# A change to a kernel

A Trainium2 kernel in Tile. Each change is traced through the code before it is run; then its result is given, and at the end why.

## The inputs

From the reference program:

~~~python
D_MODEL = 1024
BATCH = 1
SEQ = 512
DEPTH = 2
GRID_W = 64
CTX_LEN = 256
HEAD_DIM = 64
D_MIX = D_MODEL
RWKV_WIDTH = D_MIX // 4
RWKV_HEADS = RWKV_WIDTH // HEAD_DIM
RWKV_LORA_W = 64
RWKV_LORA_A = 64
RWKV_LORA_G = 128
RWKV_IN = 3 * RWKV_WIDTH + RWKV_LORA_W + RWKV_LORA_A + RWKV_LORA_G
RWKV_SPLITS = (RWKV_WIDTH, 2 * RWKV_WIDTH, 3 * RWKV_WIDTH, 3 * RWKV_WIDTH + RWKV_LORA_W, 3 * RWKV_WIDTH + RWKV_LORA_W + RWKV_LORA_A)
CONV_W = 3
GN_EPS = 64e-5
S5_WIDTH = D_MIX // 4
S5_CH = 16
S5_GROUPS = S5_WIDTH // S5_CH
S5_STATE = 64
ATT_WIDTH = D_MIX - RWKV_WIDTH - S5_WIDTH
ATT_HEADS = ATT_WIDTH // HEAD_DIM
ATT_KV_HEADS = 2
ATT_GQ = ATT_HEADS // ATT_KV_HEADS
WINDOW = 128
ATT_BLOCK = 128
ROPE_BASE = 10000.0
IN_SPLITS = (RWKV_IN, RWKV_IN + S5_WIDTH, RWKV_IN + S5_WIDTH + ATT_WIDTH, RWKV_IN + S5_WIDTH + ATT_WIDTH + ATT_KV_HEADS * HEAD_DIM)
D_IN = IN_SPLITS[-1] + ATT_KV_HEADS * HEAD_DIM
N_GROUPS = 4
EXPERTS_PER_GROUP = 8
TOP_K_EXPERT = 2
N_MOD = 6
~~~

The reference program's inputs, by name, type and shape:

~~~text
x: float32 [1, 512, 1024]
c: float32 [1, 1024]
ctx: float32 [1, 256, 1024]
c_ctx: float32 [1024]
w_mod: float32 [2, 1024, 6144]
b_mod: float32 [2, 6144]
w_in: float32 [2, 1024, 2048]
rwkv_conv: float32 [2, 3, 1024]
rwkv_w0: float32 [2, 2, 256]
rwkv_w2: float32 [2, 2, 64, 256]
rwkv_a0: float32 [2, 2, 256]
rwkv_a2: float32 [2, 2, 64, 256]
rwkv_g2: float32 [2, 128, 256]
rwkv_k_k: float32 [2, 256]
rwkv_k_a: float32 [2, 256]
rwkv_r_k: float32 [2, 4, 64]
rwkv_gn_w: float32 [2, 256]
rwkv_gn_b: float32 [2, 256]
s5_lam_re: float32 [2, 2, 16, 64]
s5_lam_im: float32 [2, 2, 16, 64]
s5_log_dt: float32 [2, 2, 16]
s5_b_re: float32 [2, 16, 64, 16]
s5_b_im: float32 [2, 16, 64, 16]
s5_c_re: float32 [2, 16, 16, 64]
s5_c_im: float32 [2, 16, 16, 64]
s5_d: float32 [2, 256]
s5_glu_w: float32 [2, 256, 256]
s5_glu_b: float32 [2, 256]
attn_sink: float32 [2, 8]
w_out: float32 [2, 1024, 1024]
ln1_g: float32 [2, 1024]
ln1_b: float32 [2, 1024]
ln2_g: float32 [2, 1024]
ln2_b: float32 [2, 1024]
router_group_w: float32 [2, 1024, 4]
router_group_b: float32 [2, 4]
router_expert_w: float32 [2, 1024, 32]
router_expert_b: float32 [2, 32]
expert_w_gate: float32 [2, 32, 1024, 512]
expert_w_up: float32 [2, 32, 1024, 512]
expert_w_down: float32 [2, 32, 512, 1024]
~~~

## The kernel

This version passes the check below. Parts that the changes do not touch are left out, as marked.

~~~python
import itertools
import math
from contextlib import ExitStack
import numpy as np
import concourse.bass as bass
import concourse.tile as tile
from concourse import mybir
from concourse.masks import make_identity
F32 = mybir.dt.float32
BF = mybir.dt.bfloat16
I32 = mybir.dt.int32
F32R = mybir.dt.float32r
# ... lines 13 to 17 left out
D = 1024
CT, LT = 256, 512
T = CT + LT
# ... lines 21 to 25 left out
class K:
    def __init__(self, tc, a):
        self.tc, self.nc, self.a = tc, tc.nc, a
        self.dr = {}
        self.stream = ('m', 8)
    def dram(self, name, shape, dt=F32):
        if name not in self.dr:
            self.dr[name] = self.nc.dram_tensor(name, shape, dt).ap()
        return self.dr[name]
    def bank(self):
        return self.ps.tile([128, 512], F32, name='b_' + self.stream[0], tag='b_' + self.stream[0], bufs=self.stream[1])
    def pool(self, name, st, **kw):
        return st.enter_context(self.tc.tile_pool(name=name, bufs=1, **kw))
# ... lines 39 to 42 left out
def row(ap):
    return ap.rearrange("(o n) -> o n", o=1)
# ... lines 45 to 62 left out
def mod_c(k):
    nc = k.nc
    cc = k.cp.tile([128, 8, 32], F32, name='cc')
    nc.vector.memset(cc, 0.0)
    t = k.cp.tile([128, 2, 8], F32, name='ct')
# ... lines 68 to 71 left out
    pm = k.cp.tile([128, 4, 32], F32, name='pm')
    nc.gpsimd.iota(pm, pattern=[[-32, 4], [-1, 32]], base=0, channel_multiplier=1, allow_small_or_imprecise_dtypes=True)
    nc.vector.tensor_scalar(pm, pm, 0.0, None, op0=ALU.is_equal)
    k.sel = k.cp.tile([128, 2], F32, name='sel')
    nc.vector.tensor_reduce(k.sel, pm[:, :, 0:2].rearrange("p g s -> p s g"), axis=AX.X, op=ALU.add)
    k.cols = []
    for l in range(2):
        bc = k.cp.tile([128, 16], F32, name='bmc%d' % l)
        nc.scalar.dma_start(bc, k.a['b_mod'][l, 0:2048].rearrange("(j p) -> p j", p=128))
        k.cols.append((k.cp.tile([128, 2, 8, 2], F32, name='cols%d' % l), bc))
def mod_unit(k, l, mp, c0, n, bufs=2):
# ... lines 83 to 86 left out
    p, p2 = b[:, 0:n], b[:, n:]
    for kk in range(8):
        g = kk % 4
        nc.tensor.matmul(p[32 * g:32 * g + 32, :], k.cc[:, kk, :], wt[:, kk, :], start=kk < 4, stop=kk >= 4, tile_position=(0, 32 * g))
    r = mp.tile([128, n], F32, name='mres', bufs=bufs)
    nc.scalar.copy(r, p)
    v = c0 // 1024
    if n == 512:
        p2 = k.bank()
    if v < 2:
        cols, bc = k.cols[l]
        j0, m = c0 // 128, n // 128
        for j in range(m):
            nc.tensor.matmul(p2[:, 2 * j:2 * j + 2], r[:, 128 * j:128 * j + 128], k.sel, start=True, stop=True)
        nc.vector.scalar_tensor_tensor(cols[:, v, j0 % 8:j0 % 8 + m, :], p2[:, 0:2 * m].rearrange("p (j s) -> p j s", s=2), float(v),
                                       bc[:, j0:j0 + m, None].to_broadcast([128, m, 2]), op0=ALU.add, op1=ALU.add)
        return
    nc.tensor.matmul(p2[0:2, 0:n], k.sel, r, start=True, stop=True)
    b = mp.tile([2, n], F32, name='bmr', bufs=bufs)
    nc.scalar.dma_start(b, row(k.a['b_mod'][l, c0:c0 + n]).to_broadcast([2, n]))
    o = mp.tile([2, n], F32, name='mrow', bufs=bufs)
    nc.vector.scalar_tensor_tensor(o, p2[0:2, 0:n], 1.0 if v == 4 else 0.0, b, op0=ALU.add, op1=ALU.add)
    nc.scalar.dma_start(k.dram('modrow%d' % l, [2, 4, 1024])[:, v - 2, c0 % 1024:c0 % 1024 + n], o)
def x_tile(k, l, xT, i, x):
# ... lines 111 to 113 left out
    for h in range(2):
# ... lines 115 to 117 left out
        for j in range(4):
# ... lines 119 to 122 left out
            else:
                nc.scalar.activation(o, p[:, 128 * j:128 * j + 128], AF.Identity, bias=cols[:, 0, kk, q:q + 1], scale=cols[:, 1, kk, q:q + 1])
def proj(k, l, pp, xT, sink, tiles):
# ... lines 126 to 128 left out
    wt, at = None, None
    for m in tiles:
        if at != m // 4:
            at = m // 4
            if (l, at) in k.win:
                wt = k.win[l, at]
            else:
                wt = k.win[l, at] = pp.tile([128, 8, 512], F32, name='win', bufs=2)
                nc.sync.dma_start(wt, w[:, :, at * 512:at * 512 + 512])
# ... lines 138 to 145 left out
def rwkv_consts(k):
    nc, c = k.nc, k.cp
    k.cum, k.msk = [], []
    for d in range(2):
# ... lines 150 to 155 left out
        s = c.tile([128, 2, 64], F32, name='msk%d' % d)
        st = ALU.is_gt if d == 0 else ALU.is_lt
        for h in range(2):
            r = slice(64 * h, 64 * h + 64)
            nc.vector.tensor_scalar(s[r, 0, :], k.jp[r, r], 0.0, None, op0=st)
            nc.vector.tensor_scalar(s[r, 1, :], k.jp[r, r], 0.0, None, op0=op)
        k.msk.append(s)
    k.blk = c.tile([128, 2], F32, name='blk')
    nc.vector.memset(k.blk, 0.0)
    for h in range(2):
        nc.vector.memset(k.blk[64 * h:64 * h + 64, h:h + 1], -EM05)
    k.hpm = c.tile([128, 2], F32, name='hpm')
    nc.vector.memset(k.hpm, 0.0)
    for h in range(2):
# ... lines 170 to 189 stand in the diff
    for j in range(3):
        k.nc.scalar.dma_start(cv[:, :, j], k.a['rwkv_conv'][l, j].rearrange("(m p) -> p m", p=128))
    return cv
def conv_sink(k, P, cv, cvd, m, s, p, n):
    nc = k.nc
    c0 = SEGS[s][0]
    o = P.tile([128, 512], F32, name='cvs', bufs=3)
    nc.scalar.activation(o[:, :n], p[:, :n], AF.Copy, scale=cv[:, m, 1:2])
    nc.vector.scalar_tensor_tensor(o[:, 1:n], p[:, 0:n - 1], cv[:, m, 0:1], o[:, 1:n], op0=ALU.mult, op1=ALU.add)
    nc.vector.scalar_tensor_tensor(o[:, 0:n - 1], p[:, 1:n], cv[:, m, 2:3], o[:, 0:n - 1], op0=ALU.mult, op1=ALU.add)
    to_tiles(k, cvd, m, c0, n, o)
# ... lines 201 to 229 stand in the diff
        if out:
            GL[i] = P.tile([128, 128], F32, name='gl%d' % i)
            A.activation(GL[i], Cv[:, 7, :], AF.Tanh, scale=0.5)
# ... lines 233 to 247 stand in the diff
        o = slice(128 * m0, 512)
        A.copy(rk[:, o], p[:, o])
        r, kt = rk[:, 0:256], rk[:, 256:512]
        p = k.bank()
        for m in range(2):
            tr(k, p[:, m * 128:m * 128 + 128], Cv[:, 4 + m, :])
        VT[i] = P.tile([128, 256], F32, name='vt%d' % i)
        A.copy(VT[i], p[:, 0:256])
        kk = Q.tile([128, 256], F32, name='kk', bufs=2)
        sq = Q.tile([128, 256], F32, name='sq', bufs=1)
        G.tensor_tensor(kk, kt, pb['k_k'], op=ALU.mult)
        G.tensor_tensor(sq, kk, kk, op=ALU.mult)
        ss = Q.tile([128, 4], F32, name='ss', bufs=2)
        V.tensor_reduce(ss, sq.rearrange("p (h n) -> p h n", h=4), axis=AX.X, op=ALU.add)
# ... lines 262 to 265 left out
        for d in range(2):
            nc.tensor.matmul(c[:, 256 * d:256 * d + 256], k.cum[d], sg[:, 256 * d:256 * d + 256], start=True, stop=True)
        pg = k.bank()
        for d in range(2):
            for q in range(2):
                j = d * 2 + q
                nc.tensor.matmul(pg[:, 2 * j:2 * j + 2], sg[:, 256 * d + 128 * q:256 * d + 128 * q + 128], k.blk, start=True, stop=True)
        gc = P.tile([128, 8], F32, name='gc%d' % i)
        A.activation(gc, pg[:, 0:8], AF.Exp)
# ... lines 275 to 292 stand in the diff
            ks = Q.tile([128, 256], F32, name='ks', tag='sq', bufs=1)
            G.tensor_tensor(ks, kd[:, 0], kd[:, 1], op=ALU.add)
            G.tensor_tensor(ks, ks, pb['r_k'], op=ALU.mult)
            G.tensor_tensor(ks, ks, r, op=ALU.mult)
            bon[i] = P.tile([128, 4], F32, name='b4_%d' % i)
            V.tensor_reduce(bon[i], ks.rearrange("p (h n) -> p h n", h=4), axis=AX.X, op=ALU.add)
            V.tensor_tensor(rh, rh, r[:, None, :].to_broadcast([128, 2, 256]), op=ALU.mult)
        kh, bt = kd, av
# ... lines 301 to 352 stand in the diff
        G.memset(Bm, 0.0)
# ... lines 354 to 361 stand in the diff
            G.memset(x.rearrange("p i t -> p (i t)")[:, r0:32 * n:33], 1.0)
        for j in range(31, 0, -1):
            w = 32 - j
            x = Xh[:, j - R:j - R + 1, j:32] if j >= R else Xl[:, j:j + 1, j:32]
            for eng, t, y, r0, r1 in ((V, tm, Xh, R, j), (G, tl, Xl, 0, min(j, R))):
                n = r1 - r0
                if n > 0:
                    eng.tensor_tensor(t[:, 0:n, j:32], Bm[:, r0:r1, j:j + 1].to_broadcast([112, n, w]), x.to_broadcast([112, n, w]), op=ALU.mult)
                    eng.tensor_tensor(y[:, 0:n, j:32], y[:, 0:n, j:32], t[:, 0:n, j:32], op=ALU.subtract)
        V.tensor_copy(tm[:, :, R:32], Xh.rearrange("p i t -> p t i"))
        G.tensor_copy(tm[:, :, 0:R], Xl.rearrange("p i t -> p t i"))
        for q in range(2):
            f, v = slice(24 * q, 24 * q + 24), slice(64 + 24 * q, 88 + 24 * q)
            nc.sync.dma_start(dblk(inv_o, s0, q)[:, 0:R], Xl[f])
            nc.sync.dma_start(dblk(inv_o, s0, q)[:, R:32], Xh[f])
            nc.scalar.dma_start(dblk(inv_o, s0 + 24, q), tm[v])
# ... lines 378 to 452 stand in the diff
                nc.tensor.matmul(p3[64 * hp:64 * hp + 64, 64 * q:64 * q + 64], kb[:, 64 * h:64 * h + 64], vu[:, 64 * h:64 * h + 64],
                                 start=True, stop=True)
                yield
            gc, gm = GM[i]
            t = Q.tile([128, 2, 64], F32, name='st%d' % d, bufs=2)
            pv = p3[:, 0:128].rearrange("p (q v) -> p q v", q=2)
            if n:
                V.tensor_tensor(t, pv, S0[1], op=ALU.add)
            else:
                V.tensor_copy(t, pv)
            yield
            sb = Q.tile([128, 2, 2, 64], F32, name='sb%d' % d, bufs=2)
            g = gm.rearrange("p (e q c) h -> p e q c h", e=2, q=2)[:, d, :, cp, :]
            V.tensor_tensor(sb, t[:, :, None, :].to_broadcast([128, 2, 2, 64]), g[:, :, :, None].to_broadcast([128, 2, 2, 64]), op=ALU.mult)
            sn = Q.tile([128, 2, 64], F32, name='sn%d' % d, bufs=2)
            g = gc.rearrange("p (e q c) -> p e q c", e=2, q=2)[:, d, :, cp]
            G.tensor_tensor(sn, t, g[:, :, None].to_broadcast([128, 2, 64]), op=ALU.mult)
            S[d] = (sb, sn)
# ... lines 471 to 485 stand in the diff
            Ytm[i] = P.tile([128, 256], F32, name='y', bufs=5)
        y = Ytm[i]
        if c in seen:
            V.tensor_tensor(y[own], p4[own, 0:256], y[own], op=ALU.add)
        else:
# ... lines 491 to 497 stand in the diff
        h4 = lambda z: z.rearrange("p (h n) -> p h n", h=4)
        for j, i in enumerate(tiles):
            y = Ytm[i]
            V.tensor_reduce(mv[:, j], h4(y), axis=AX.X, op=ALU.add)
            V.tensor_scalar(mv[:, j], mv[:, j], 1.0 / 64, None, op0=ALU.mult)
            V.tensor_tensor(h4(y), h4(y), mv[:, j, :, None].to_broadcast([128, 4, 64]), op=ALU.subtract)
            s2 = Q.tile([128, 256], F32, name='sq', bufs=1)
            G.tensor_tensor(s2, y, y, op=ALU.mult)
            V.tensor_reduce(vv[:, j], h4(s2), axis=AX.X, op=ALU.add)
        vf = vv.rearrange("p a h -> p (a h)")
        G.tensor_scalar(vf, vf, 1.0 / 64, 64e-5, op0=ALU.mult, op1=ALU.add)
        G.tensor_tensor(vf, vf, k.mh[:, 0:4 * n], op=ALU.pow)
        for j, i in enumerate(tiles):
            y = Ytm[i]
            V.tensor_tensor(h4(y), h4(y), vv[:, j, :, None].to_broadcast([128, 4, 64]), op=ALU.mult)
            G.tensor_tensor(y, y, pb['gn_w'], op=ALU.mult)
            G.tensor_tensor(y, y, pb['gn_b'], op=ALU.add)
            s2 = Q.tile([128, 256], F32, name='sq', bufs=1)
            V.tensor_tensor(h4(s2), h4(VT[i]), bon[i][:, :, None].to_broadcast([128, 4, 64]), op=ALU.mult)
            G.tensor_tensor(y, y, s2, op=ALU.add)
            p = k.bank()
            nc.tensor.matmul(p[:, 0:256], GL[i], g2, start=True, stop=True)
            V.tensor_tensor(y, y, p[:, 0:256], op=ALU.mult)
# ... lines 521 to 571 stand in the diff
    z = zp.tile([128, 3072], F32, name='zinv')
    nc.gpsimd.memset(z, 0.0)
    nc.sync.dma_start(k.dram('inv_out', [96, 64, 64]).rearrange("a i t -> (a i t)").rearrange("(p x) -> p x", p=128), z)
def rope_tables():
    f = np.float32
    inv = (f(10000.0) ** (-np.arange(16, dtype=f) / f(16))).astype(f)
# ... lines 578 to 581 left out
def attn_consts(k):
    nc, c = k.nc, k.cp
# ... lines 584 to 590 left out
def attention(k, l, st, qd, kvd, yd):
    nc = k.nc
    V, A, G = nc.vector, nc.scalar, nc.gpsimd
    P = k.pool('att', st)
    emit_ctx = l == 0
    sink = P.tile([128, 8], F32, name='sink')
    A.dma_start(sink, row(k.a['attn_sink'][l]).to_broadcast([128, 8]))
    vt = P.tile([128, 6, 128], F32, name='vta')
    for q in range(0, 6, 3):
# ... lines 600 to 604 left out
        A.copy(vt[:, q:q + 3, :], p[:, 0:384].rearrange("p (j t) -> p j t", j=3))
    def rope(x, turned, i, n):
        rp = P.tile([128, 2, 128], F32, name='rope', bufs=1)
        A.dma_start(rp, k.a['rope'][:, :, 128 * i:128 * i + 128].rearrange("s p t -> p s t"))
        sh = [128, n, 128]
        G.tensor_tensor(turned, turned, rp[:, 1:2, :].to_broadcast(sh), op=ALU.mult)
        V.tensor_tensor(x, x, rp[:, 0:1, :].to_broadcast(sh), op=ALU.mult)
        V.tensor_tensor(x, x, turned, op=ALU.add)
    kd = P.tile([128, 2, T], F32, name='kd')
    for h in range(2):
        A.dma_start(kd[64 * h:64 * h + 64], kvd[:, 0, :].rearrange("(v p) t -> p v t", p=64))
    for i in range(4):
        t = P.tile([128, 2, 128], F32, name='kr', tag='qr', bufs=1)
        c = slice(CT + 128 * i, CT + 128 * i + 128)
# ... lines 619 to 622 left out
        rope(kd[:, :, c], t, i, 2)
    def block(q, keys):
        nk = len(keys)
        w = min(128 * nk, 512)
        qb = P.tile([128, 4, 128], F32, name='qb', bufs=2)
# ... lines 628 to 636 left out
        for r in range(2):
            PT = {}
            for v in range(2):
# ... lines 640 to 642 left out
                for e in range(2):
# ... lines 644 to 646 left out
                    while c < nk:
# ... lines 648 to 650 left out
                        dst = a[:, 128 * c:128 * f] if c < 4 else b[:, 128 * e:128 * e + 128]
                        nc.tensor.matmul(dst, lhs, kd[64 * r:64 * r + 64, v, 128 * keys[c][0]:128 * keys[f - 1][0] + 128],
                                         start=c == 0 or (c == 4 and e == 0), stop=True, skip_group_check=True)
                        c = f
                    for c, (t, m) in enumerate(keys):
                        if m is not None:
                            nc.tensor.matmul(a[:, 128 * c:128 * c + 128], k.idb, k.band[m], start=False, stop=True, skip_group_check=True)
                    V.tensor_reduce(mx[:, 0, e:e + 1], a[:, 0:w], axis=AX.X, op=ALU.max)
                    aa.append(a)
                sm = P.tile([128, 4, 2], F32, name='sm', bufs=3)
                src = mx[:, 0]
                if b is not None:
                    V.tensor_reduce(mx[:, 1], b[:, 0:256].rearrange("p (e t) -> p e t", e=2), axis=AX.X, op=ALU.max)
                    V.tensor_tensor(mx[:, 0], mx[:, 0], mx[:, 1], op=ALU.max)
                sk = sink[:, 4 * v + r:4 * v + r + 3:2]
                V.scalar_tensor_tensor(sm[:, 0], src, 0.125, sk, op0=ALU.mult, op1=ALU.max)
                V.tensor_scalar(sm[:, 1], sm[:, 0], -1.0, None, op0=ALU.mult)
                G.tensor_tensor(sm[:, 3], sk, sm[:, 0], op=ALU.subtract)
# ... lines 669 to 671 left out
                for e in range(2):
                    t = P.tile([128, 640], F32, name='pr', bufs=3)
                    A.activation(t[:, 0:w], aa[e][:, 0:w], AF.Exp, bias=sm[:, 1, e:e + 1], scale=0.125, accum_out=s2[:, 0, e:e + 1])
# ... lines 675 to 712 left out
    V = k.nc.vector
# ... lines 714 to 717 left out
    V.tensor_scalar(t, r, 1.4426950408889634, MAGIC, op0=ALU.mult, op1=ALU.add)
# ... lines 719 to 721 left out
    V.tensor_scalar(t, t, 127.0, 8388608.0, op0=ALU.add, op1=ALU.mult)
# ... lines 723 to 725 left out
    V.tensor_scalar(p, r, cs[7], cs[6], op0=ALU.mult, op1=ALU.add)
    for j in range(5, -1, -1):
        V.tensor_tensor(p, p, r, op=ALU.mult)
        V.tensor_scalar(p, p, cs[j], None, op0=ALU.add)
    V.tensor_tensor(out, p, i.bitcast(F32), op=ALU.mult)
# ... lines 731 to 737 left out
def s5_params(k, l, P):
    nc, a = k.nc, k.a
    V, A, G = nc.vector, nc.scalar, nc.gpsimd
# ... lines 741 to 753 left out
        return P.tile([128, w], F32, name=n)
    def mul(o, x, y):
        V.tensor_tensor(o, x, y, op=ALU.mult)
# ... lines 757 to 760 left out
    V.tensor_scalar(q, r, 0.15915494309189535, MAGIC, op0=ALU.mult, op1=ALU.add)
    V.tensor_scalar(q, q, -MAGIC, None, op0=ALU.add)
    for c in (-6.28125, -1.9340515136718750e-3, -1.2556659146741148e-6):
        V.scalar_tensor_tensor(r, q, c, r, op0=ALU.mult, op1=ALU.add)
# ... lines 765 to 770 left out
    ar, ai = P.tile([128, 9, 32], F32, name='s_ar'), P.tile([128, 9, 32], F32, name='s_ai')
# ... lines 772 to 778 left out
        V.tensor_tensor(o_r, o_r, t, op=ALU.subtract)
        mul(o_i, x_r, y_i)
        mul(t, x_i, y_r)
        V.tensor_tensor(o_i, o_i, t, op=ALU.add)
# ... lines 783 to 788 left out
    c0, s0 = ph[:, 0], ph[:, 1]
    for n in range(9):
        if n < 2:
            c1, s1 = new('s_c%d' % n), new('s_s%d' % n)
        else:
            c1, s1 = rc[:, n - 2], rs[:, n - 2]
        cmul(c1, s1, c0, s0, c0, s0, t4[:, 0])
        c0, s0 = c1, s1
# ... lines 797 to 804 left out
    V.tensor_tensor(den, den, t, op=ALU.add)
# ... lines 806 to 810 left out
    V.tensor_tensor(cr, cr, t, op=ALU.add)
# ... lines 812 to 814 left out
    V.tensor_tensor(ci, ci, t, op=ALU.subtract)
# ... lines 816 to 839 left out
    return dict(ar=ar, ai=ai, ais=ais, rc=rc, rs=rs, m8=m8, cr=cr, cs=cs, B=B, C=C)
def s5_tables(k, l, d, hf, z, P, Kc):
    nc = k.nc
    V, A, G = nc.vector, nc.scalar, nc.gpsimd
# ... lines 844 to 852 left out
        V.tensor_tensor(bb[n], bb[n], t, op=ALU.add if n == 0 else ALU.subtract)
# ... lines 854 to 860 left out
    order = (lambda x: rev(pw(x, 0, 8))) if d == 0 else (lambda x: pw(x, 0, 8))
    V.tensor_tensor(ep, order(z['ar'])[:, :, :, None].to_broadcast(s4), bb[0][:, :, None, :].to_broadcast(s4), op=ALU.mult)
    V.tensor_tensor(tp, order(z['ais'])[:, :, :, None].to_broadcast(s4), bb[1][:, :, None, :].to_broadcast(s4), op=ALU.mult)
    G.tensor_tensor(ep, ep, tp, op=ALU.add)
    em = [P.tile([128, 8, 128], F32, name='s_em%d' % n, bufs=1) for n in range(2)]
    for q in range(2):
# ... lines 867 to 870 left out
        pv = p.rearrange("p (g h x) -> p g h x", g=4, h=2)
# ... lines 872 to 879 left out
    V.tensor_tensor(l1, pw(z['ar'], 0, 9)[:, :, :, None].to_broadcast(s9), c1[:, :, None, :].to_broadcast(s9), op=ALU.mult)
    V.tensor_tensor(t9, pw(z['ai'], 0, 9)[:, :, :, None].to_broadcast(s9), c2[:, :, None, :].to_broadcast(s9), op=ALU.mult)
    G.tensor_tensor(l1, l1, t9, op=ALU.add)
# ... lines 883 to 910 left out
        V.tensor_tensor(t1, t1, x, op=ALU.subtract)
        G.tensor_tensor(t2, S[:, :, 0:e], pc, op=ALU.mult)
        G.tensor_tensor(y, C[:, :, 0:e], pS, op=ALU.mult)
        G.tensor_tensor(t2, t2, y, op=ALU.add)
# ... lines 915 to 921 left out
def s5(k, l, P, uF, yd):
    nc, a = k.nc, k.a
    V, A, G = nc.vector, nc.scalar, nc.gpsimd
# ... lines 925 to 933 left out
    for m in range(2):
        for s, (c0, n) in enumerate(SEGS):
# ... lines 936 to 940 left out
            sg = P.tile([128, 512], F32, name='s_sg', bufs=2)
# ... lines 942 to 944 left out
def s5_half(k, l, hf, P, z, uF, zT):
    nc, a = k.nc, k.a
    V, A, G = nc.vector, nc.scalar, nc.gpsimd
# ... lines 948 to 952 left out
    for s0 in (0, 4):
# ... lines 954 to 956 left out
        pv = p[0:96, :].rearrange("p (s g c) -> p g s c", s=4, g=8)
# ... lines 958 to 964 left out
    py = [k.bank() for _ in range(2)]
    for d in range(2):
# ... lines 967 to 970 left out
        for q in range(2):
            g4 = slice(4 * q, 4 * q + 4)
            for n, dst in ((0, E), (1, E2)):
# ... lines 974 to 976 left out
                pv = p[:, 0:384].rearrange("p (g j) -> p g j", g=4)
                tab = w['C'] if n == 0 else w['S']
                for m0, js in segs:
                    src = pv[:, :, js]
                    m = slice(m0, m0 + src.shape[2])
                    V.tensor_tensor(dst[:, g4, m], src, tab[:, g4, m], op=ALU.mult)
        G.tensor_tensor(E, E, E2, op=ALU.add)
# ... lines 984 to 986 left out
        GS = P.tile([128, 8, 96], F32, name='s_GS', bufs=1)
        for dst, tab, eng in ((GC, w['C'], V), (GS, w['S'], G)):
# ... lines 989 to 1013 left out
def brow(k, P, name, src, n=D, bufs=1):
# ... lines 1015 to 1017 left out
def layer_norm(k, P, t, g, b):
    nc = k.nc
    st = P.tile([128, 2, 6], F32, name='ln_st', bufs=2)
# ... lines 1021 to 1030 left out
class Route:
    def __init__(self, k, l, P, W, NT):
        nc, a, self.k, self.l, self.P, self.W = k.nc, k.a, k, l, P, W
# ... lines 1034 to 1045 left out
        return self.P.tile(s, dt, name='r_' + n, bufs=bufs)
    def first_of(self, out, val, mx, rev, tmp, n):
        V = self.k.nc.vector
        V.scalar_tensor_tensor(tmp, val, mx, rev, op0=ALU.is_equal, op1=ALU.mult)
        m = self.new('fo%d' % n, [128, 1])
        V.tensor_reduce(m, tmp, axis=AX.X, op=ALU.max)
        V.tensor_scalar(out, tmp, m, None, op0=ALU.is_equal)
    def tile(self, t, hT):
        k, nc, new = self.k, self.k.nc, self.new
        V = nc.vector
# ... lines 1056 to 1076 left out
        V.tensor_reduce(m1, e8, axis=AX.X, op=ALU.max)
# ... lines 1078 to 1080 left out
        V.tensor_reduce(m2, e8b, axis=AX.X, op=ALU.max)
        self.first_of(o[:, 1], e8b, m2, k.rev8, t8, 8)
        w = self.w[:, :, t]
        V.tensor_tensor(d, m2, m1, op=ALU.subtract)
        nc.scalar.activation(d, d, AF.Exp)
        V.scalar_tensor_tensor(den, d, 1.0, gs, op0=ALU.add, op1=ALU.mult)
# ... lines 1087 to 1091 left out
        A = new('A', [128, 32], BF)
# ... lines 1093 to 1096 left out
        rk, tm, pf, pos = new('rk', [128, 32]), new('tm', [128, 2, 32]), new('pf', [128, 2]), new('pos', [128, 2], I32)
# ... lines 1098 to 1102 left out
        V.tensor_reduce(pf, tm, axis=AX.X, op=ALU.add)
# ... lines 1104 to 1110 left out
    def finish(self):
        k, nc, W = self.k, self.k.nc, self.W
        V = nc.vector
# ... lines 1114 to 1116 left out
        V.tensor_tensor(cnt, self.base, k.eb, op=ALU.subtract)
        V.tensor_tensor(tv, cnt[:, :, None].to_broadcast([128, 32, 11]), k.thr[:, None, :].to_broadcast([128, 32, 11]), op=ALU.is_gt)
        V.tensor_reduce(nf, tv, axis=AX.X, op=ALU.add)
# ... lines 1120 to 1133 left out
        pv = p[:, 0:32 * (NB + 2)].rearrange("p (b e) -> p b e", e=32)
# ... lines 1135 to 1153 left out
        G = nc.gpsimd
# ... lines 1155 to 1167 left out
def mix_out(k, l, P, rt, yd, x_src, x1, hd):
# ... lines 1169 to 1181 left out
        k.stream = ('m', 4)
# ... lines 1183 to 1186 left out
    def rest(i):
# ... lines 1188 to 1190 left out
        gt, sh, sc = rows[s]
        xt = P.tile([128, D], F32, name='xt', bufs=1)
# ... lines 1193 to 1197 left out
        nc.vector.scalar_tensor_tensor(t, xt, ALPHA, t, op0=ALU.mult, op1=ALU.add)
# ... lines 1199 to 1202 left out
        nc.gpsimd.tensor_tensor(h, t, sc, op=ALU.mult)
# ... lines 1204 to 1207 left out
        k.stream = ('r', 4)
# ... lines 1209 to 1220 left out
NB = 3
# ... lines 1222 to 1246 left out
def tokens_T(k, M, xg):
# ... lines 1248 to 1251 left out
    for q in range(2):
        p = k.bank()
        pv = p.rearrange("p (k t) -> p k t", k=4)
# ... lines 1255 to 1276 left out
    py = k.bank()
# ... lines 1278 to 1285 left out
class Weights:
# ... lines 1287 to 1289 left out
        self.src = [(a['expert_w_gate'][l], {'k': 8}, FE), (a['expert_w_up'][l], {'k': 8}, FE), (a['expert_w_down'][l], {'p': 128}, D)]
    def tile(self):
        i = self.n % sum(n for _, n in self.pools)
        self.n += 1
        for q, (P, n) in enumerate(self.pools):
            if i < n:
                return P.tile([128, 4096], F32, name='w%d' % q, bufs=n)
            i -= n
    def fetch(self, e, j):
        src, kw, f = self.src[j]
# ... lines 1300 to 1360 left out
def combine(k, l, P, w, yb, x1, put):
    nc, a = k.nc, k.a
    yf = yb.rearrange("(r h) d -> r (h d)", h=2)
    mr = k.dram('modrow%d' % l, [2, 4, 1024])
# ... lines 1365 to 1367 left out
    for i in range(t0, 6):
        s = 1 if i < 2 else 0
        if s not in gts:
            gts[s] = brow(k, P, 'g2%d' % s, mr[s, 3])
# ... lines 1372 to 1376 left out
        nc.scalar.activation(u, u, AF.Copy, scale=w[:, 0, t:t + 1])
# ... lines 1378 to 1382 left out
def input_side(k, l, XT, xT):
    nc = k.nc
    dr = {n: k.dram(n + str(l), s) for n, s in (('cvd', [6, 128, 8, 128]), ('qd', [6, 128, 4, 128]), ('kvd', [128, 2, T]), ('yd', [6, 128, 8, 128]))}
    with ExitStack() as st:
        S = k.pool('s5', st)
        W = k.pool('win', st)
        cv = conv_weights(k, l, S)
        uF = S.tile([128, 2, T], F32, name='uF')
        def sink(m, s, p, n):
            c0 = SEGS[s][0]
            if m < 8:
                conv_sink(k, W, cv, dr['cvd'], m, s, p, n)
                return
            if m < 10:
                nc.scalar.copy(uF[:, m - 8, c0:c0 + n], p[:, :n])
                return
            o = W.tile([128, 512], F32, name='qs', bufs=2)
            (nc.scalar.copy if m % 2 else nc.vector.tensor_copy)(o[:, :n], p[:, :n])
            if m < 14:
                to_tiles(k, dr['qd'], m - 10, c0, n, o, nc.scalar)
            else:
                nc.scalar.dma_start(dr['kvd'][:, m - 14, c0:c0 + n], o[:, :n])
        k.win = {}
        k.stream = ('m', 3)
        proj(k, l, W, xT, sink, (8, 9))
        k.stream = ('s', 5)
        s5(k, l, S, uF, dr['yd'])
        k.stream = ('m', 3)
        proj(k, l, W, xT, sink, (10, 11, 0, 1, 2, 3, 4, 5, 6, 7, 12, 13, 14, 15))
    return dr
def trunk(tc, a, out):
    k = K(tc, a)
    nc = k.nc
    with ExitStack() as st:
        k.cp = k.pool('c', st)
# ... lines 1418 to 1426 left out
        x2 = k.dram('x2', [T, D])
        sX = ExitStack()
        X = k.pool('xt', sX)
        xT = X.tile([128, 8, T], F32, name='xT')
        with ExitStack() as s1:
            psum(s1)
            k.stream = ('m', 8)
# ... lines 1434 to 1446 left out
        for l in range(2):
            NTOK = T if l == 0 else LT
            hd, yb, x1 = k.dram('hd%d' % l, [NTOK, D]), k.dram('yb%d' % l, [3072, 512]), k.dram('x1_%d' % l, [NTOK, D])
            with ExitStack() as s1:
                psum(s1)
                dr = input_side(k, l, X, xT)
            sX.close()
            with ExitStack() as s1:
                psum(s1)
                RW = k.pool('rw', s1)
                pb, wa, g2 = rwkv_weights(k, l, RW)
                fill = lambda n: None
                if l == 0:
                    mp = k.pool('mod', s1)
                    units = iter([(q, c0) for q in range(2) for c0 in range(2048 if q == 0 else 0, 6144, 128)])
# ... lines 1462 to 1468 stand in the diff
            with ExitStack() as s1:
                WL = k.pool('lay', s1)
                W1 = k.pool('w1', s1)
                wts = Weights(k, l, W1, 6)
                with ExitStack() as s2:
                    psum(s2)
                    P = k.pool('mix', s2)
                    rt = Route(k, l, P, WL, NTOK // 128)
                    mix_out(k, l, P, rt, dr['yd'], x_in if l == 0 else (lambda i: x2[128 * i:128 * i + 128]), x1, hd)
                for e in range(2):
                    wts.get(e)
                with ExitStack() as s2:
                    psum(s2)
                    k.stream = ('m', 8)
# ... lines 1483 to 1485 left out
            if l == 0:
                sX = ExitStack()
                X = k.pool('xt', sX)
                xT = X.tile([128, 8, T], F32, name='xT')
# ... lines 1490 to 1495 left out
            with ExitStack() as s1:
                psum(s1)
                k.stream = ('m', 8)
                combine(k, l, k.pool('cmb', s1), rt.w, yb, x1, put)
_INS = ['x', 'c', 'ctx', 'c_ctx', 'w_mod', 'b_mod', 'w_in', 'rwkv_conv', 'rwkv_w0', 'rwkv_w2', 'rwkv_a0', 'rwkv_a2',
        'rwkv_g2', 'rwkv_k_k', 'rwkv_k_a', 'rwkv_r_k', 'rwkv_gn_w', 'rwkv_gn_b', 's5_lam_re', 's5_lam_im', 's5_log_dt',
# ... lines 1502 to 1518 left out
~~~

## The check

Each version is built for the chip and then run in the instruction-level simulator with its race detector on. The run must end, and the outputs must be finite and agree with the reference within bounds. A version can fail by a data race, a semaphore race, a deadlock, NaN or inf, wrong values, a read of memory that it has not written, or a refusal by the build. The simulator fills memory that was never written with NaN and refuses most reads of bytes that still belong to an earlier tile. Tile gives a tile its slot at its first write; tiles of one tag take their slots in the order in which the code first writes them, while other ready work may be reordered; a deadlock over slots is found when the kernel is built.

## Change 1, to the kernel above

~~~diff
--- before.py
+++ after.py
@@ -170,20 +170,20 @@
         nc.vector.memset(k.hpm[64 * h:64 * h + 64, h:h + 1], 1.0)
 def rwkv_weights(k, l, rp):
     nc, a = k.nc, k.a
+    wa = rp.tile([128, 2, 256], F32, name='wa2')
+    nc.scalar.dma_start(wa[0:64], a['rwkv_w2'][l].rearrange("d r n -> r d n"))
+    nc.scalar.dma_start(wa[64:128], a['rwkv_a2'][l].rearrange("d r n -> r d n"))
+    g2 = rp.tile([128, 256], F32, name='g2')
+    nc.scalar.dma_start(g2, a['rwkv_g2'][l])
     pb = {}
+    for n in ('w0', 'a0'):
+        pb[n] = rp.tile([128, 512], F32, name='b_' + n)
+        nc.scalar.dma_start(pb[n], row(a['rwkv_' + n][l].rearrange("d n -> (d n)")).to_broadcast([128, 512]))
     for n, w in (('k_k', 256), ('k_a', 256), ('gn_w', 256), ('gn_b', 256)):
         pb[n] = rp.tile([128, w], F32, name='b_' + n)
         nc.scalar.dma_start(pb[n], row(a['rwkv_' + n][l]).to_broadcast([128, w]))
     pb['r_k'] = rp.tile([128, 256], F32, name='b_rk')
     nc.scalar.dma_start(pb['r_k'], row(a['rwkv_r_k'][l].rearrange("h n -> (h n)")).to_broadcast([128, 256]))
-    for n in ('w0', 'a0'):
-        pb[n] = rp.tile([128, 512], F32, name='b_' + n)
-        nc.scalar.dma_start(pb[n], row(a['rwkv_' + n][l].rearrange("d n -> (d n)")).to_broadcast([128, 512]))
-    wa = rp.tile([128, 2, 256], F32, name='wa2')
-    nc.scalar.dma_start(wa[0:64], a['rwkv_w2'][l].rearrange("d r n -> r d n"))
-    nc.scalar.dma_start(wa[64:128], a['rwkv_a2'][l].rearrange("d r n -> r d n"))
-    g2 = rp.tile([128, 256], F32, name='g2')
-    nc.scalar.dma_start(g2, a['rwkv_g2'][l])
     return pb, wa, g2
 def conv_weights(k, l, P):
     cv = P.tile([128, 8, 3], F32, name='cvw')
@@ -201,29 +201,31 @@
 def to_tiles(k, d, m, c0, n, o, eng=None):
     i = c0 // 128
     (eng or k.nc.sync).dma_start(d[i:i + n // 128, :, m, :].rearrange("i p t -> p i t"), o[:, :n].rearrange("p (i t) -> p i t", t=128))
-def rwkv(k, l, st, cvd, pb, wa, g2, yd, FS, CS, fill=lambda n: None):
+def rwkv(k, l, st, cvd, pb, wa, g2, yd, streams, fill=lambda n: None):
     nc, tc = k.nc, k.tc
     emit_ctx = l == 0
     P = k.pool('rwA', st)
     Q = k.pool('rwB', st)
     V, G, A = nc.vector, nc.gpsimd, nc.scalar
-    kbd = k.dram('kbd%d' % l, [6, 128, 2, 2, 256])
+    rec = k.dram('rec%d' % l, [12, 2, 128, 1024])
+    sca = k.dram('sca%d' % l, [12, 8, 128, 64])
+    atd = k.dram('atd%d' % l, [12, 128, 2, 256])
     def sigmoid(t):
         A.activation(t, t, AF.Tanh, scale=0.5)
         V.tensor_scalar(t, t, 0.5, 0.5, op0=ALU.mult, op1=ALU.add)
-    AR, SC, X, GM, VT, GL = {}, {}, {}, {}, {}, {}
+    GM, VT, GL = {}, {}, {}
+    SB = 3
+    FS, GS, CS = streams
     bon, Ytm = {}, {}
-    inv_d = k.dram('inv_in', [96, 64, 64])
     inv_o = k.dram('inv_out', [96, 64, 64])
     inv_t = k.dram('inv_t', [96, 32, 32])
-    order = (0, 1, 2, 5, 3, 4)
     batches = (((0, 1, 2), (0, 1, 5)), ((3, 4, 5), (2, 3, 4)))
     slot = {(i, d): 6 * b + 3 * d + j for b in range(2) for d in range(2) for j, i in enumerate(batches[b][d])}
     F = {}
     def front(i):
         out = emit_ctx or i >= 2
         k.stream = FS
-        Cv = Q.tile([128, 8, 128], F32, name='cvt', tag='f4', bufs=3)
+        Cv = Q.tile([128, 8, 128], F32, name='cvt', tag='f4', bufs=2)
         m0, m1 = (0, 8) if out else (2, 7)
         nc.sync.dma_start(Cv[:, m0:m1, :], cvd[i, :, m0:m1, :])
         A.activation(Cv[0:64, 6, :], Cv[0:64, 6, :], AF.Tanh)
@@ -233,15 +235,15 @@
             V.tensor_scalar(GL[i], GL[i], 0.5, 0.5, op0=ALU.mult, op1=ALU.add)
         p = k.bank()
         nc.tensor.matmul(p, Cv[0:64, 6, :], wa[0:64].rearrange("r d n -> r (d n)"), start=True, stop=True)
-        sg = Q.tile([128, 512], F32, name='sg', bufs=1)
+        sg = Q.tile([128, 512], F32, name='sg', bufs=2)
         V.tensor_tensor(sg, p, pb['w0'], op=ALU.add)
         sigmoid(sg)
         p = k.bank()
         nc.tensor.matmul(p, Cv[64:128, 6, :], wa[64:128].rearrange("r d n -> r (d n)"), start=True, stop=True)
-        av = Q.tile([128, 2, 256], F32, name='av', bufs=2)
+        av = Q.tile([128, 2, 256], F32, name='av', bufs=3)
         V.tensor_tensor(av.rearrange("p d n -> p (d n)"), p, pb['a0'], op=ALU.add)
         sigmoid(av)
-        rk = Q.tile([128, 512], F32, name='rk', bufs=1)
+        rk = Q.tile([128, 512], F32, name='rk', bufs=2)
         p = k.bank()
         for m in range(m0, 4):
             tr(k, p[:, m * 128:m * 128 + 128], Cv[:, m, :])
@@ -275,18 +277,18 @@
         gm = P.tile([128, 8, 2], F32, name='gm%d' % i)
         G.tensor_tensor(gm, gc[:, :, None].to_broadcast([128, 8, 2]), k.hpm[:, None, :].to_broadcast([128, 8, 2]), op=ALU.mult)
         GM[i] = (gc, gm)
-        kd = Q.tile([128, 2, 256], F32, name='kd', bufs=2)
+        kd = Q.tile([128, 2, 256], F32, name='kd', bufs=3)
         V.scalar_tensor_tensor(kd, av, -1.0, pb['k_a'][:, None, :].to_broadcast([128, 2, 256]), op0=ALU.add, op1=ALU.mult)
         V.scalar_tensor_tensor(kd, kd, 1.0, kt[:, None, :].to_broadcast([128, 2, 256]), op0=ALU.add, op1=ALU.mult)
         cm = c.rearrange("p (d n) -> p d n", d=2)
-        at = Q.tile([128, 2, 256], F32, name='e1', bufs=2)
+        at = Q.tile([128, 2, 256], F32, name='e1', bufs=3)
         e2 = Q.tile([128, 2, 256], F32, name='e2')
         V.scalar_tensor_tensor(at, sg.rearrange("p (d n) -> p d n", d=2), EM05, cm, op0=ALU.mult, op1=ALU.add)
         A.activation(at, at, AF.Exp)
         A.activation(e2, cm, AF.Exp, scale=-1.0)
         rh = None
         if out:
-            rh = Q.tile([128, 2, 256], F32, name='e3', bufs=2)
+            rh = Q.tile([128, 2, 256], F32, name='e3', bufs=3)
             A.activation(rh, cm, AF.Exp)
         V.tensor_tensor(at, at, kk[:, None, :].to_broadcast([128, 2, 256]), op=ALU.mult)
         if out:
@@ -301,52 +303,64 @@
         V.tensor_tensor(kh, kd, e2, op=ALU.mult)
         G.tensor_tensor(bt, av, e2, op=ALU.mult)
         G.tensor_tensor(bt, bt, kk[:, None, :].to_broadcast([128, 2, 256]), op=ALU.mult)
-        nc.scalar.dma_start(kbd[i, :, 0], kh)
-        nc.scalar.dma_start(kbd[i, :, 1], bt)
+        for d in range(2):
+            z = slot[i, d]
+            for src, r, c, q in ((kh[:, d], 0, 0, nc.scalar), (bt[:, d], 64, 0, nc.scalar), (VT[i], 0, 256, nc.sync)):
+                q.dma_start(rec[z, :, r:r + 64, c:c + 256], src)
+            nc.sync.dma_start(atd[z, :, 0], at[:, d, :])
         F[i] = at, rh, bt, kh
     def back(i):
         out = emit_ctx or i >= 2
-        k.stream = FS
+        k.stream = GS
         at, rh, bt, kh = F.pop(i)
         n = 2 if out else 1
+        vv = Q.tile([64, 2, 256], F32, name='vv', bufs=2)
+        nc.scalar.dma_start(vv, rec[slot[i, 0], :, 0:64, 256:512].rearrange("c t x -> t c x"))
         for d in range(2):
-            ar = P.tile([128, 2, 2, 128], F32, name='ar', bufs=8)
+            z = slot[i, d]
+            ar = Q.tile([128, 2, 2, 2, 64], F32, name='ar', bufs=2)
             p = k.bank()
             for s, src in ((0, at), (1, rh))[0:n]:
                 for q in range(2):
                     tr(k, p[:, 256 * s + q * 128:256 * s + q * 128 + 128], src[:, d, q * 128:q * 128 + 128])
-            A.copy(ar[:, :, 0:n, :], p[:, 0:256 * n].rearrange("p (s q t) -> p q s t", s=n, q=2))
-            AR[i, d] = ar
-            bk = Q.tile([128, 2, 4, 64], F32, name='bk', bufs=2)
+                A.copy(ar[:, s].rearrange("p c q t -> p q c t"), p[:, 256 * s:256 * s + 256].rearrange("p (q c t) -> p q c t", q=2, c=2))
+            if out:
+                nc.scalar.dma_start(rec[z, :, :, 640:768].rearrange("c p x -> p c x"), ar[:, 1].rearrange("p c q t -> p c (q t)"))
+            bk = Q.tile([128, 2, 2, 2, 64], F32, name='bk', bufs=2)
             p = k.bank()
             for s, src in ((0, bt), (1, kh)):
                 for q in range(2):
                     tr(k, p[:, 256 * s + q * 128:256 * s + q * 128 + 128], src[:, d, q * 128:q * 128 + 128])
                 pv = p[:, 256 * s:256 * s + 256].rearrange("p (q c t) -> p q c t", q=2, c=2)
-                A.copy(bk[:, :, 0::3, :] if s else bk[:, :, 1:3, :], pv)
+                A.copy(bk[:, :, :, 1 - s, :], pv)
+            sc = Q.tile([128, 2, 2, 2, 2, 64], F32, name='sc', bufs=2)
             for hp in range(2):
                 r_ = slice(64 * hp, 64 * hp + 64)
                 p = k.bank()
                 pv = p.rearrange("p (c q s t) -> p c q s t", c=2, q=2, s=2)
                 for q in range(2):
                     for cp in range(2):
-                        nc.tensor.matmul(pv[:, cp, q, 0:n, :], bk[r_, q, 2 * cp:2 * cp + 2, :].rearrange("p s t -> p (s t)"),
-                                         ar[r_, q, 0:n, 64 * cp:64 * cp + 64], start=True, stop=True)
-                sc = P.tile([128, 2, 2, 2, 64], F32, name='sc', bufs=16)
-                V.tensor_tensor(sc.rearrange("p c q s t -> p (c q) s t")[:, :, 0:n, :], p.rearrange("p (c s t) -> p c s t", c=4, s=2)[:, :, 0:n, :],
-                                k.msk[d][:, None, 0:n, :].to_broadcast([128, 4, n, 64]), op=ALU.mult)
-                SC[i, d, hp] = sc
-                s0 = slot[i, d] * 8
+                        nc.tensor.matmul(pv[:, cp, q, 0:n, :], bk[r_, q, cp].rearrange("p s t -> p (s t)"),
+                                         ar[r_, 0:n, cp, q, :], start=True, stop=True)
+                for s in range(n):
+                    V.tensor_tensor(sc[:, s, :, hp], pv[:, :, :, s, :], k.msk[d][:, None, s:s + 1, :].to_broadcast([128, 2, 2, 64]), op=ALU.mult)
+            nc.sync.dma_start(sca[z].rearrange("a p t -> p a t"), sc[:, 0].rearrange("p c h q t -> p (c h q) t"))
+            if out:
+                nc.sync.dma_start(rec[z, :, :, 768:1024].rearrange("c p x -> p c x"), sc[:, 1].rearrange("p c h q t -> p c (h q t)"))
+            p = k.bank()
+            for h in range(4):
+                q, hp = divmod(h, 2)
                 for cp in range(2):
-                    oth = slice(64 - 64 * cp, 128 - 64 * cp)
-                    dst = inv_d[s0 + 4 * cp:s0 + 4 * cp + 4].rearrange("(q h) i t -> h i q t", h=2)[hp]
-                    nc.sync.dma_start(dst, sc[oth, cp, :, 0, :])
+                    nc.tensor.matmul(p[64 * cp:64 * cp + 64, 64 * h:64 * h + 64], sc[0:64, 0, cp, hp, q, :], vv[:, cp, 64 * h:64 * h + 64], start=True, stop=True)
+            r1 = Q.tile([128, 256], F32, name='r1', bufs=2)
+            A.copy(r1, p[:, 0:256])
+            nc.scalar.dma_start(atd[z, :, 1], r1)
     def dblk(ap, s0, q):
         return bass.AP(tensor=ap.tensor, offset=ap.offset + s0 * 4096 + 2080 * q, ap=[[4096, 24], [64, 32], [1, 32]])
     def inverse(b):
-        R = 6
-        Bm = Q.tile([112, 32, 32], F32, name='Bm', tag='f4', bufs=3)
-        tm = Q.tile([112, 32, 32], F32, name='itm', tag='f4', bufs=3)
+        R = 4
+        Bm = Q.tile([112, 32, 32], F32, name='Bm')
+        tm = Q.tile([112, 32, 32], F32, name='itm')
         Xl = Q.tile([112, R, 32], F32, name='Xl')
         Xh = Q.tile([112, 32 - R, 32], F32, name='Xh')
         tl = Q.tile([112, R, 32], F32, name='tl')
@@ -354,8 +368,10 @@
         V.memset(tm, 0.0)
         s0 = b * 48
         for q in range(2):
-            nc.sync.dma_start(Bm[24 * q:24 * q + 24], dblk(inv_d, s0, q))
-            nc.scalar.dma_start(tm[64 + 24 * q:88 + 24 * q], dblk(inv_d, s0 + 24, q))
+            for d, t, o in ((0, Bm, 24 * q), (1, tm, 64 + 24 * q)):
+                src = bass.AP(tensor=sca.tensor, offset=sca.offset + (6 * b + 3 * d) * 65536 + (64 + 32 * q) * 64 + 32 * q,
+                              ap=[[8192, 24], [64, 32], [1, 32]])
+                (nc.scalar if d else nc.sync).dma_start(t[o:o + 24], src)
         V.tensor_copy(Bm[64:112], tm[64:112].rearrange("p i t -> p t i"))
         for x, r0, n in ((Xl, 0, R), (Xh, R, 32 - R)):
             G.memset(x, 0.0)
@@ -378,75 +394,74 @@
         nc.sync.dma_start(inv_t[s0:s0 + 24], tm[0:24])
         nc.scalar.dma_start(inv_t[s0 + 24:s0 + 48, 0:R], Xl[88:112])
         nc.scalar.dma_start(inv_t[s0 + 24:s0 + 48, R:32], Xh[88:112])
-        for d in range(2):
-            for i in batches[b][d]:
-                if not (b == 1 and i == (5, 2)[d]):
-                    full_inverse(i, d)
-    def full_inverse(i, d):
-        k.stream = FS
-        s0 = slot[i, d] * 8
-        x = P.tile([128, 4, 64], F32, name='x', bufs=6)
-        t = Q.tile([128, 4, 32], F32, name='xt', bufs=2)
+    def solve(i, d):
+        k.stream = CS
+        z = slot[i, d]
+        s0 = z * 8
+        u, v = 64 + 32 * d, 32 - 32 * d
+        ab = Q.tile([128, 8, 32], F32, name='ab', bufs=SB)
+        nc.sync.dma_start(ab[u:u + 32], sca[z, :, u:u + 32, v:v + 32].rearrange("a p t -> p a t"))
+        at = Q.tile([128, 2, 256], F32, name='atl', bufs=SB)
+        nc.scalar.dma_start(at, atd[z])
+        x = Q.tile([128, 4, 64], F32, name='x', bufs=SB)
         for cp in range(2):
-            o = 64 - 64 * cp
-            nc.sync.dma_start(x[o:o + 64], inv_o[s0 + 4 * cp:s0 + 4 * cp + 4].rearrange("h i t -> i h t"))
-            nc.scalar.dma_start(t[o + 32 * d:o + 32 * d + 32], inv_t[s0 + 4 * cp:s0 + 4 * cp + 4].rearrange("h i t -> i h t"))
-        X[i, d] = x
+            nc.sync.dma_start(x[64 * cp:64 * cp + 64], inv_o[s0 + 4 * cp:s0 + 4 * cp + 4].rearrange("h i t -> i h t"))
+        t = Q.tile([128, 8, 32], F32, name='xt', bufs=SB)
+        nc.scalar.dma_start(t[u:u + 32], inv_t[s0:s0 + 8].rearrange("h i t -> i h t"))
         p = k.bank()
         w = Q.tile([128, 4, 32], F32, name='xw', bufs=2)
         for cp in range(2):
-            o = 64 - 64 * cp
-            u, v = o + 32 * d, o + 32 - 32 * d
+            v = 64 * cp + 32 - 32 * d
             for h in range(4):
-                q, hp = divmod(h, 2)
-                nc.tensor.matmul(p[v:v + 32, 32 * h:32 * h + 32], SC[i, d, hp][u:u + 32, cp, q, 0, 32 - 32 * d:64 - 32 * d],
-                                 t[u:u + 32, h, :], start=True, stop=True, tile_position=(u, v))
+                nc.tensor.matmul(p[v:v + 32, 32 * h:32 * h + 32], ab[u:u + 32, 4 * cp + h, :],
+                                 t[u:u + 32, 4 * cp + h, :], start=True, stop=True, tile_position=(u, v))
             A.copy(w[v:v + 32], p[v:v + 32, 0:128].rearrange("p (h t) -> p h t", h=4))
         p = k.bank()
         for cp in range(2):
-            o = 64 - 64 * cp
-            u, v = o + 32 * d, o + 32 - 32 * d
+            u, v = 64 * cp + 32 * d, 64 * cp + 32 - 32 * d
             for h in range(4):
                 nc.tensor.matmul(p[u:u + 32, 32 * h:32 * h + 32], w[v:v + 32, h, :], x[v:v + 32, h, 32 - 32 * d:64 - 32 * d],
                                  start=True, stop=True, tile_position=(v, u))
             V.tensor_scalar(x[u:u + 32, :, 32 - 32 * d:64 - 32 * d], p[u:u + 32, 0:128].rearrange("p (h t) -> p h t", h=4), -1.0, None, op0=ALU.mult)
+        own = [slice(0, 64), slice(64, 128)]
+        heads = [(hq, 2 * (hq % 2) + hq // 2) for hq in range(4)]
+        xa = Q.tile([128, 2, 128], F32, name='xa', bufs=2)
+        W = Q.tile([128, 2, 256], F32, name='W', bufs=1)
+        for cp in range(2):
+            p = k.bank()
+            for hq, h in heads:
+                hp, q = divmod(hq, 2)
+                nc.tensor.matmul(p[64 * hp:64 * hp + 64, 64 * q:64 * q + 64], at[own[cp], 0, 64 * h:64 * h + 64], x[own[cp], hq, :], start=True, stop=True)
+            for hq, h in heads:
+                nc.tensor.matmul(p[64:128, 256 + 64 * h:320 + 64 * h], x[own[cp], hq, :], at[own[cp], 1, 64 * h:64 * h + 64], start=True, stop=True)
+            A.activation(xa[:, cp], p[:, 0:128], AF.Copy, scale=-1.0)
+            V.tensor_scalar(W[64:128, cp], p[64:128, 256:512], -1.0, None, op0=ALU.mult)
+        nc.scalar.dma_start(rec[z, :, :, 512:640].rearrange("c p x -> p c x"), xa)
+        nc.sync.dma_start(rec[z, :, 64:128, 256:512].rearrange("c t x -> t c x"), W[64:128])
     chain = (tuple(range(12)), (3, 2, 1, 0, 11, 10, 9, 8, 7, 6, 5, 4))
     S = [None, None]
     seen = set()
     def step(n, d):
         c = chain[d][n]
         i, cp = divmod(c, 2)
-        own, oth = slice(64 * cp, 64 * cp + 64), slice(64 - 64 * cp, 128 - 64 * cp)
+        own, lo = slice(64 * cp, 64 * cp + 64), slice(64, 128)
         emit = emit_ctx or i >= 2
-        vt = VT[i]
         S0 = S[d]
+        R = Q.tile([128, 1024], F32, name='rec%d' % d, bufs=2)
+        f = 1024 if emit else 640
+        nc.sync.dma_start(R[:, 0:f], rec[slot[i, d], cp, :, 0:f])
+        kb, vu, xa, rf = R[:, 0:256], R[:, 256:512], R[:, 512:640], R[:, 640:768]
+        sc = R[:, 768:1024].rearrange("p (h t) -> p h t", h=4)
+        if n:
+            k.stream = (FS, GS)[d]
+            p2 = k.bank()
+            for q in range(2):
+                nc.tensor.matmul(p2[lo, 128 * q:128 * q + 128], xa[:, 64 * q:64 * q + 64], S0[0][:, q].rearrange("p h v -> p (h v)"), start=True, stop=True)
+                yield
+            V.tensor_tensor(vu[lo], p2[lo, 0:256], vu[lo], op=ALU.add)
+            yield
         if n < 11:
-            kb = Q.tile([128, 256], F32, name='kb%d' % d, bufs=2)
-            nc.sync.dma_start(kb[own], kbd[i, own, 0, d, :])
-            nc.sync.dma_start(kb[oth], kbd[i, own, 1, d, :])
-        vu = Q.tile([128, 256], F32, name='vu%d' % d, bufs=2)
-        G.tensor_copy(vu[own], vt[own])
-        p1 = k.bank()
-        if n:
-            for q in range(2):
-                nc.tensor.matmul(p1[oth, 128 * q:128 * q + 128], AR[i, d][:, q, 0, own], S0[0][:, q].rearrange("p h v -> p (h v)"),
-                                 start=q == 0, stop=False, skip_group_check=True)
-                yield
-        for h in range(4):
-            q, hp = divmod(h, 2)
-            nc.tensor.matmul(p1[oth, 64 * h:64 * h + 64], SC[i, d, hp][own, cp, q, 0, :], vt[own, 64 * h:64 * h + 64],
-                             start=not n and h == 0, stop=True, skip_group_check=True)
-            yield
-        r1 = Q.tile([128, 256], F32, name='r1%d' % d, bufs=2)
-        A.copy(r1[oth], p1[oth, 0:256])
-        yield
-        p2 = k.bank()
-        for h in range(4):
-            nc.tensor.matmul(p2[oth, 64 * h:64 * h + 64], X[i, d][oth, h, :], r1[oth, 64 * h:64 * h + 64], start=True, stop=True)
-            yield
-        A.activation(vu[oth], p2[oth, 0:256], AF.Copy, scale=-1.0)
-        yield
-        if n < 11:
+            k.stream = (FS, GS)[d]
             p3 = k.bank()
             for h in (0, 2, 1, 3) if d else (1, 3, 0, 2):
                 q, hp = divmod(h, 2)
@@ -471,15 +486,16 @@
             yield
         if not emit:
             return
+        k.stream = (FS, GS)[d]
         p4 = k.bank()
         if n:
             for q in range(2):
-                nc.tensor.matmul(p4[own, 128 * q:128 * q + 128], AR[i, d][:, q, 1, own], S0[0][:, q].rearrange("p h v -> p (h v)"),
+                nc.tensor.matmul(p4[own, 128 * q:128 * q + 128], rf[:, 64 * q:64 * q + 64], S0[0][:, q].rearrange("p h v -> p (h v)"),
                                  start=q == 0, stop=False, skip_group_check=True)
                 yield
         for h in range(4):
             q, hp = divmod(h, 2)
-            nc.tensor.matmul(p4[own, 64 * h:64 * h + 64], SC[i, d, hp][:, cp, q, 1, :], vu[:, 64 * h:64 * h + 64],
+            nc.tensor.matmul(p4[own, 64 * h:64 * h + 64], sc[:, 2 * hp + q, :], vu[:, 64 * h:64 * h + 64],
                              start=not n and h == 0, stop=True, skip_group_check=True)
             yield
         if i not in Ytm:
@@ -491,7 +507,7 @@
             A.copy(y[own], p4[own, 0:256])
             seen.add(c)
     def finish(tiles):
-        k.stream = FS
+        k.stream = CS
         n = len(tiles)
         mv = Q.tile([128, n, 4], F32, name='gmv', bufs=2)
         vv = Q.tile([128, n, 4], F32, name='gvv', bufs=2)
@@ -521,51 +537,48 @@
             p = k.bank()
             for m in range(2):
                 tr(k, p[:, 128 * m:128 * m + 128], y[:, 128 * m:128 * m + 128])
-            o = Q.tile([128, 256], F32, name='yo', bufs=2)
+            o = Q.tile([128, 256], F32, name='yo', bufs=1)
             A.copy(o, p[:, 0:256])
             nc.scalar.dma_start(yd[i, :, 0:2, :], o.rearrange("p (m t) -> p m t", m=2))
     groups = {3: (0, 1), 9: (3, 4), 11: (2, 5)}
     def steps(ns):
         for n in ns:
             live = [step(n, d) for d in range(2)]
-            k.stream = CS
             while live:
                 live = [s for s in live if next(s, s) is not s]
             if n in groups and (emit_ctx or n > 3):
                 finish(groups[n])
     def filler(n):
-        k.stream = FS
+        k.stream = CS
         fill(n)
+    def solves(b):
+        for j in range(3):
+            for d in range(2):
+                solve(batches[b][d][j], d)
     front(0)
     front(1)
     back(0)
     front(2)
-    filler(4)
     back(1)
     front(5)
-    filler(4)
     back(2)
-    filler(4)
+    front(3)
     back(5)
     inverse(0)
-    filler(12)
-    steps((0, 1))
-    front(3)
-    steps((2,))
-    filler(4)
     front(4)
-    steps((3,))
-    filler(4)
     back(3)
     back(4)
+    solves(0)
+    filler(20)
     inverse(1)
-    filler(12)
+    filler(20)
+    for n in range(4):
+        steps((n,))
+        filler(3)
+    solves(1)
     for n in range(4, 12):
         steps((n,))
-        if n == 5:
-            full_inverse(5, 0)
-            full_inverse(2, 1)
-        filler(5)
+        filler(3)
     filler(99)
 def zero_inv(k, zp):
     nc = k.nc
@@ -1462,7 +1475,7 @@
                     def fill(n):
                         for q, c0 in itertools.islice(units, n):
                             mod_unit(k, q, mp, c0, 128)
-                rwkv(k, l, s1, dr['cvd'], pb, wa, g2, dr['yd'], ('m', 3), ('c', 2), fill)
+                rwkv(k, l, s1, dr['cvd'], pb, wa, g2, dr['yd'], (('f', 2), ('g', 2), ('c', 1)), fill)
                 k.stream = ('a', 3)
                 with ExitStack() as s2:
                     attention(k, l, s2, dr['qd'], dr['kvd'], dr['yd'])
~~~

### Trace

1. The hunks, in order.
   - `rwkv_weights` reorders its loads; names and shapes are unchanged.
   - `rwkv` takes three streams and declares DRAM `rec`, `sca` and `atd` in place of `kbd` and `inv_in`.
   - `front` deepens tags (`sg`, `rk` 2; `av`, `kd`, `e1`, `e3` 3) and cuts `f4` to 2. It now writes k, b, v and `at` to DRAM.
   - `back` reshapes `ar`, `bk` and `sc`, writes `sca` and `rec`, and computes `r1` with a new tile `vv`.
   - `inverse` sets R = 4, gives `Bm` and `itm` their own tags, and reads `sca` directly.
   - `solve` replaces `full_inverse`.
   - `step` loads one `R` record per trip.
   - `finish` and `filler` move to CS, `yo` gets one buffer, and the schedule is reordered.
   - The call passes ('f',2), ('g',2), ('c',1).

2. PSUM banks. Attention's `('a', 3)` shares the scope: 2+2+1+3 = 8, the chip's count. Does the one-bank stream c block itself? In `solve` each `p` is read by `A.copy`, `V.tensor_scalar` or `A.activation` before the next first write. `finish` consumes the GL product before the transposes. `mod_unit` at n = 128 puts `p` and `p2` in one bank, and its extra bank is taken only at n == 512. In `front`, `c` and `pg` live together on f, which holds two. No cycle arises.

3. Interleaved steps. `k.stream = (FS, GS)[d]` stands directly before each `k.bank()` with no yield between. d=0 therefore owns f and d=1 owns g, and p2, p3, p4 follow in turn. The new mixing of the generators cannot swap the tags.

4. Slots of tiles passed from `front` to `back`. Order: front 0, 1; back 0; front 2; back 1; front 5; back 2; front 3; back 5; inverse 0; front 4; back 3, 4. At most two tiles sit in `F`, against three buffers of `av`, `kd` and `e1`. With `bufs=2`, `Cv` dies inside its front. `Bm` and `itm` at one buffer are released by inverse 0 before inverse 1. This closes.

5. Who writes `rec`? For z, `front` fills rows 0:64 columns 0:256 with k, rows 64:128 with b, and rows 0:64 columns 256:512 with v. `solve` fills rows 64:128 columns 256:512 with `W[64:128]`, and 512:640 with `xa`. `back` fills 640:768 and 768:1024 only if `out`. `step` reads `f = 1024 if emit else 640`, and `emit` uses the same condition. At layer 1, tile 0 stops at 640, so no unwritten byte is read.

6. Shapes of those writes. The destination `rec[z, :, r:r + 64, c:c + 256]` is [2, 64, 256] and the source is [128, 256], both 32768 elements. In order, tokens 0..63 go to c = 0 and 64..127 to c = 1. Could the build refuse unequal ranks? No printed line decides it, and the Trainium skill does not say. The partition dimension stays dim 0 on the SBUF side, as the skill's DMA page demands. This remains a residual risk. The loop rebinds `r`, `c` and `q` only after their last use in the function.

7. `back` layouts. `bk[:, :, :, 1 - s, :]` puts b (s=0) at index 1 and k at index 0, so score rows 0:64 are k and 64:128 are b, matching `vu` rows v then u. `ar[r_, 0:n, cp, q, :]` is [64, n, 64] and the output slice [128, n, 64]. The mask broadcast is [128,1,1,64] to [128,2,2,64], and both halves of `msk` are filled alike. The `r1` matmul uses `sc[0:64, 0, ...]` and `vv`, both starting at partition 0. `vv` reads the v rows of slot [i,0], which `front(i)` wrote. All operands are written.

8. `sca` addressing. Index a is (c hp q), with z stride 8·128·64 = 65536 and a stride 8192. For b=1, d=1, q=1, the source starts at z=9, row 96, column 32; 24 blocks cover z 9..11. Rows 64:128 are the b block that `inv_in` formerly held. Partitions: `Bm` 0..47, `tm` 64..111. Backs of 0, 1, 2, 5 precede inverse 0, and those of 3 and 4 precede inverse 1. Does the raw `bass.AP` hide the dependency? It keeps `sca.tensor`, so the access history still names that tensor. Closed.

9. R = 4. `Xl` diagonal: 0:128:33 gives four elements. `Xh`: 4:896:33 gives 28, ending at 895. At j=31 the row is `Xh[:, 27:28]`; at j=4, `Xh[:, 0:1]`; at j=3, `Xl[:, 3:4]`. Output widths 0:4 and 4:32 cover every column.

10. `solve`. For d=0, `ab` loads rows 64:96, columns 32:64, and `t` lands at 64:96. For cp=1 the first product writes p[96:128] at tile_position (64, 96); the second uses `w` and `x` at 96:128 and writes 64:96. For d=1, u=96 and v=0 for loading; cp=0 writes 0:32, then 32:64. Operand partitions agree each time. `inv_o` off-diagonals come from `zero_inv`; the remaining corner is filled here.

11. Head order. hq = 2hp+q, and `heads` gives h = 2(hq%2)+hq//2 = 2q+hp. Every `x` and `ab` index uses hq, every channel slice of `at` uses h, and `sc` uses 2hp+q. Consistent.

12. Algebra. Formerly u = −Xᵀ(at·S + scᵀv). Now `xa` = −atᵀX, so `xaᵀS` = −Xᵀ at S, and `W` = −Xᵀ r1. `vu[lo]` adds them, with one PSUM input, which the Vector engine permits. At n=0, `W` alone is right since S is zero. `atd[z,:,0]` is written after `at` has been multiplied by `kk`.

13. Repeated `start=True` in `solve`. Each clears written-bits over its bank and quadrants, not data, as the skill's PSUM page says. None of these products accumulates, so earlier blocks keep their values.

14. Schedule. `solves(0)` follows inverse 0 and precedes steps 0–3, which use tiles 0 and 1. `solves(1)` follows inverse 1 and precedes steps 4–11. Every slot is solved once.

15. Space. Changed tags came to 109.75 KiB: `f4` 12, `sc` 32, `ar` 16, `x` 6, the rest 43.75. They now come to 110.5 KiB, with `rec` 16, `sc` 8, `f4`+`Bm`+`itm` 16, `solve` loads 15. Growth is 0.75 KiB; the full total cannot be formed from the printed lines.

16. No fault is established. The riskiest new access is the `rec` record read in `step`, closed by the matching `out`/`emit` conditions and by `solves` preceding the steps. The unequal DMA ranks and 0.75 KiB of space are what remains of doubt. The forecast is a pass.

Verdict before the run: it passes the check (chance of passing: 80 in 100).

### Result

The version passed the check.

## Why change 1 passed

A near version deadlocked:

~~~text
DeadlockException: Deadlock detected!
Tile qb_7188 (needed by I-7189, InstDMACopy from kernel.py::641) is waiting for a slot of tag 'qb' (without tag= or offset=, a tile's tag is its name) of pool 'att' (bufs=2); all of that tag's slots are held by qb_6672, qb_6926.
Tile b_a_6694 (needed by I-6695, InstMatmult from kernel.py::665) is waiting for a slot of tag 'b_a' (without tag= or offset=, a tile's tag is its name) of pool 'ps' (bufs=2); all of that tag's slots are held by b_a_6686, b_a_6687.
[cut]
~~~

From that version to this one:

~~~diff
--- before.py
+++ after.py
@@ -1476,6 +1476,6 @@
                         for q, c0 in itertools.islice(units, n):
                             mod_unit(k, q, mp, c0, 128)
-                rwkv(k, l, s1, dr['cvd'], pb, wa, g2, dr['yd'], (('f', 2), ('g', 2), ('c', 2)), fill)
-                k.stream = ('a', 2)
+                rwkv(k, l, s1, dr['cvd'], pb, wa, g2, dr['yd'], (('f', 2), ('g', 2), ('c', 1)), fill)
+                k.stream = ('a', 3)
                 with ExitStack() as s2:
                     attention(k, l, s2, dr['qd'], dr['kvd'], dr['yd'])
~~~

The tightest place is the PSUM budget. All three rwkv streams and attention's stream draw on pool 'ps'. This version gives `('f', 2)`, `('g', 2)`, `('c', 1)` and `('a', 3)`: eight banks, the count on the Trainium skill's PSUM page.

Attention needs three. In `block`, `aa.append(a)` keeps two score banks until `A.activation(t[:, 0:w], aa[e][:, 0:w], ...)` reads them after the maxima. When there are more than four keys, `b` is live alongside them: the fifth key of both `e` goes to `b[:, 128 * e:128 * e + 128]`, and the maximum over `b` is taken only after the `e` loop. The line creating `b` is left out.

The near version spent the eighth bank on `('c', 2)` and left `('a', 2)`. Its message shows tag 'b_a' with bufs=2, held by `b_a_6686` and `b_a_6687`, while a matmul waits for `b_a_6694`; likely these are `b` and one `a`, then the second `a`. Neither holder can be released before that matmul. The `qb` wait likely follows from it.

One bank is enough for stream c, because each bank there is read out before the next is written. The rule, that a tile waits for a slot which its holders cannot yet free, is shown by the message. Tile found the deadlock while building, so nothing reached a chip.

The trace in hindsight. The forecast was right. 

Step 2 came nearest to deciding it: the sum 2+2+1+3 = 8 and the finding that c can run on one bank both recount correctly. It never asked whether attention can live on its share, which is the point the near version failed on.

Step 2 also rests on left-out lines for `c` in `front` and `b` in `mod_unit`. Step 8's answer on the raw `bass.AP` rests partly on a reading of how access history is kept.

The pass settles, for the build and the simulator, the unequal DMA ranks of step 6 and the space of step 15, whose 109.75 and 110.5 KiB recount exactly. On a chip these are not run.

To carry over. When a change splits PSUM banks anew between tags, count for each tag, including those of later untouched code in the same pool scope, how many of its banks are live at once; a total of eight is not enough.
